# A change to a kernel

A Trainium2 kernel in raw Bass. Each change is traced through the code before it is run; then its result is given, and at the end why.

## The inputs

From the reference program:

~~~python
D_MODEL = 2048
BATCH = 1
SEQ = 256
DEPTH = 1
HEAD_DIM = 128
N_HEADS = D_MODEL // HEAD_DIM
MIX_W = N_HEADS * HEAD_DIM
A_HEADS = 3 * N_HEADS // 8
C_HEADS = N_HEADS // 4
B_HEADS = N_HEADS - A_HEADS - C_HEADS
A_W = A_HEADS * HEAD_DIM
B_W = B_HEADS * HEAD_DIM
C_W = C_HEADS * HEAD_DIM
DIL_PATTERNS = ((128, 1), (512, 4), (2048, 16))
BAND_BLK = 128
NSA_KV = 2
NSA_GROUP = B_HEADS // NSA_KV
KV_W = NSA_KV * HEAD_DIM
CMP_LEN = 32
CMP_STRIDE = 16
SLC_LEN = 64
SLC_TOPN = 8
NSA_WINDOW = 512
FORCE = 1e4
MOBA_BLK = 256
MOBA_TOPK = 3
GATHER_QBLK = 16
REL_BUCKETS = 32
REL_MAX_DIST = 1024
PEER_HEADS = 8
PEER_NKEYS = 128
PEER_EXPERTS = PEER_NKEYS * PEER_NKEYS
PEER_DQ = 256
PEER_TOPK = 16
PEER_TOKBLK = 128
PLE_DIM = 256
EPS = 1e-6
PROJ_SPLITS = (A_W, A_W, A_W, B_W, KV_W, KV_W, KV_W, KV_W, KV_W, KV_W, 3 * B_HEADS, C_W, C_W, C_W)
PROJ_COLS = sum(PROJ_SPLITS)
PROJ_BOUNDS = tuple(int(c) for c in np.cumsum(PROJ_SPLITS)[:-1])
_drawn_inputs = setup_inputs
def setup_inputs(seed: int = 0) -> dict:
    key = jax.random.key(seed)
    k = jax.random.split(key, 20)
    f32 = jnp.float32
    def nrm(kk, shape, scale):
        return jax.random.normal(kk, shape, f32) * scale
    return {
        'x': nrm(k[0], (BATCH, SEQ, D_MODEL), 1.0),
        'p': nrm(k[1], (DEPTH, BATCH, SEQ, PLE_DIM), 1.0),
        'ln_mix': 1.0 + nrm(k[2], (DEPTH, D_MODEL), 0.02),
        'w_in': nrm(k[3], (DEPTH, D_MODEL, PROJ_COLS), D_MODEL ** -0.5),
        'cmp_wk': nrm(k[4], (DEPTH, CMP_LEN, HEAD_DIM, HEAD_DIM), (CMP_LEN * HEAD_DIM) ** -0.5),
        'cmp_wv': nrm(k[5], (DEPTH, CMP_LEN, HEAD_DIM, HEAD_DIM), (CMP_LEN * HEAD_DIM) ** -0.5),
        'cmp_pos': nrm(k[6], (DEPTH, CMP_LEN, HEAD_DIM), 0.1),
        'out_norm': 1.0 + nrm(k[7], (DEPTH, MIX_W), 0.02),
        'w_out': nrm(k[8], (DEPTH, MIX_W, D_MODEL), MIX_W ** -0.5),
        'rel_bias': nrm(k[9], (REL_BUCKETS, N_HEADS), 0.5),
        'ln_ffn': 1.0 + nrm(k[10], (DEPTH, D_MODEL), 0.02),
        'peer_wq': nrm(k[11], (DEPTH, D_MODEL, PEER_HEADS * PEER_DQ), D_MODEL ** -0.5),
        'peer_keys': nrm(k[12], (DEPTH, PEER_HEADS, 2, PEER_NKEYS, PEER_DQ // 2), (PEER_DQ // 2) ** -0.5),
        'peer_u': nrm(k[13], (DEPTH, PEER_EXPERTS, D_MODEL), D_MODEL ** -0.5),
        'peer_v': nrm(k[14], (DEPTH, PEER_EXPERTS, D_MODEL), PEER_HEADS ** -0.5),
        'ln_ple': 1.0 + nrm(k[15], (DEPTH, D_MODEL), 0.02),
        'ple_gate': nrm(k[16], (DEPTH, D_MODEL, D_MODEL), D_MODEL ** -0.5),
        'ple_proj': nrm(k[17], (DEPTH, PLE_DIM, D_MODEL), PLE_DIM ** -0.5),
        'ln_final': 1.0 + nrm(k[18], (D_MODEL,), 0.02),
    }
def setup_inputs(seed=0):
    import zlib
    import numpy as np
    out = dict(_drawn_inputs(seed))
    spreads = {}
    factors = {'out_norm': 2.83, 'ln_ffn': 8.617, 'ln_ple': 64.0, 'ln_final': 8.126}
    for name, (base, spread) in spreads.items():
        noise = np.random.default_rng([zlib.crc32(name.encode()), seed]).standard_normal(out[name].shape)
        drawn = base * np.exp(spread * noise) if base else spread * noise
        out[name] = __import__('jax').numpy.asarray(drawn.astype(out[name].dtype))
    for name, factor in factors.items():
        out[name] = (out[name] * factor).astype(out[name].dtype)
    return out
~~~

## The kernel

This version passes the check below. Parts that the changes do not touch are left out, as marked.

~~~python
import math
import numpy as np
import concourse.bass as bass
from concourse import mybir
SEQ, D, HD = 256, 2048, 128
P = 128
TT = SEQ // P
KT = D // P
A_H, B_H, C_H, KV = 6, 6, 4, 2
NH = A_H + B_H + C_H
GROUP = B_H // KV
GATES = 3 * B_H
CMP_LEN, CMP_STRIDE = 32, 16
NCMP = (SEQ - CMP_LEN) // CMP_STRIDE + 1
NCMP0 = (P - CMP_LEN) // CMP_STRIDE + 1
PEER_H, NKEYS, TOPK = 8, 128, 16
PLE = 256
BUCKETS, MAX_DIST = 32, 1024
# ... lines 19 to 26 left out
QC = VW + KV
KCC, VCC = QC + C_H, QC + 2 * C_H
UNITS = VCC + C_H
GATE_COL = QC * P
V_UNITS = [*range(VA, VA + A_H), *range(VS, VS + KV), *range(VW, VW + KV), *range(VCC, VCC + C_H)]
# ... lines 32 to 37 stand in the diff
    d = np.maximum(dist, 0)
    exact = BUCKETS // 2
    logd = np.log(np.maximum(d, 1).astype(np.float32) / np.float32(exact))
    large = exact + (logd / np.float32(math.log(MAX_DIST / exact)) * np.float32(BUCKETS - exact)).astype(np.int32)
    bucket = np.where(d < exact, d, np.clip(large, exact, BUCKETS - 1))
# ... lines 43 to 63 left out
class Steps:
    def __init__(self, eng, sem):
        self.eng, self.sem, self.n, self.base = eng, sem, 0, 0
    def did(self, ins):
        ins.then_inc(self.sem, 1)
        self.n += 1
    def wait(self):
        self.eng.wait_ge(self.sem, self.base + self.n)
    def wait_apart(self):
        self.wait()
        self.eng.nop(nofuse=True)
    def enter(self, turn, per_turn):
        self.before, self.per_turn = self.n, per_turn
        self.base, self.n = self.before + turn * per_turn, 0
    def leave(self, turns):
        assert self.n == self.per_turn, (self.n, self.per_turn)
        self.base, self.n = 0, self.before + turns * self.per_turn
def build(nc, x, p, ln_mix, w_in, cmp_wk, cmp_wv, cmp_pos, out_norm, w_out, rel_bias, ln_ffn, peer_wq,
          peer_keys, peer_u, peer_v, ln_ple, ple_gate, ple_proj, ln_final, table, out):
    fp32, f32r, i32, u32 = mybir.dt.float32, mybir.dt.float32r, mybir.dt.int32, mybir.dt.uint32
    ALU, ACT, AX = mybir.AluOpType, mybir.ActivationFunctionType, mybir.AxisListType
    base = -(-nc.sbuf_base // 64) * 64
# ... lines 86 to 179 stand in the diff
    const_ready = sem("const_ready")
    x_in, small_in, keys_in = sem("x_in"), sem("small_in"), sem("keys_in")
    wg_in, wcmp_in, pproj_in = sem("wg_in"), sem("wcmp_in"), sem("pproj_in")
    gain_in = sem("gain_in")
    norms = ["mix", "ffn", "ple", "fin"]
    norm_sq = {n: sem(f"{n}_squared") for n in norms}
    norm_root = {n: sem(f"{n}_root") for n in norms}
    norm_done = {n: sem(f"{n}_normed") for n in norms}
    tr_done = {n: sem(f"{n}_transposed") for n in norms[:3]}
# ... lines 189 to 193 left out
    lo_ready = {s: sem(f"{s}_wlo") for s in stages}
    mm_done = {s: sem(f"{s}_products") for s in stages}
    evac = {s: sem(f"{s}_evacuated") for s in stages}
    NG = {"in": UNITS * P // CHUNK_C, "out": D // CHUNK_C, "wq": D // CHUNK_C, "gate": D // CHUNK_C}
    small_tr, small_sb = sem("small_transposed"), sem("small_copied")
    r_mm, r_sb, r_out, bias_in = sem("r_mm"), sem("r_sb"), sem("r_out"), sem("bias_in")
    gate_hi, gate_lo, gate_mm, gate_sig = sem("gate_hi"), sem("gate_lo"), sem("gate_mm"), sem("gate_sig")
    xcmp_ready, cmp_mm, cmp_sb = sem("xcmp_ready"), sem("cmp_mm"), sem("cmp_sb")
    vt_mm, vt_sb = sem("vt_mm"), sem("vt_sb")
    s_score, s_biased, s_prob, s_diag = sem("scores_ready"), sem("biased"), sem("probs"), sem("diag_ready")
    s_pt, s_pts, s_pv, s_ot = sem("probs_transposed"), sem("probs_t_copied"), sem("pv_done"), sem("head_out")
    g_sq, g_sum, g_root, g_rstd = sem("group_squares"), sem("group_sums"), sem("group_root"), sem("group_rstd")
    y_ready, y_hi, y_lo = sem("y_ready"), sem("y_hi"), sem("y_lo")
    kt_mm, kt_sb, sc_mm, sc_sb = sem("keys_transposed"), sem("keys_copied"), sem("key_scores"), sem("key_scores_copied")
    routed, gate_exp = sem("experts_chosen"), sem("gate_exp")
# ... lines 209 to 214 stand in the diff
    NC_ = len(CALLS)
    HEAD_ORD = {}
    for c, call in enumerate(CALLS):
        if call[7]:
            HEAD_ORD[call[4]] = len(HEAD_ORD)
    LAST = {c: call[4] for c, call in enumerate(CALLS) if call[8]}
# ... lines 221 to 227 stand in the diff
    with block:
        @block.sync
        def _(sp):
            for tt in range(TT):
                sp.dma_start(hres[:, tt, :], x[0, tt * P:(tt + 1) * P, :]).then_inc(x_in, 16)
            sp.dma_start(gain[:, :], ln_mix[0:1, :].partition_broadcast(P)).then_inc(gain_in, 16)
            def stream(stage, ngroups, first_group, gap):
                w = weights_of(stage)
                cols = ngroups * CHUNK_C
                c0 = first_group * CHUNK_C + gap
                view = w[0, :, c0:c0 + cols].rearrange("(h k q) c -> q h k c", q=P, k=CHUNK_K)
                def turn(i, peeled):
                    for r in range(RING):
                        if not peeled:
                            sp.wait_ge(lo_ready[stage], (first_group // 2 + i) * RING + r - RING + 1)
                        col = (2 * i + r // 2) * CHUNK_C
                        sp.dma_start(raw[r][:, :, :], view[:, r % 2, :, bass.ds(col, CHUNK_C)])\
                            .then_inc(landed[stage][r], 16)
                start = 0
# ... lines 247 to 252 stand in the diff
            sp.dma_start(wg[:, :, :], w_in[0, :, GATE_COL:GATE_COL + GATES].rearrange("(k q) c -> q k c", q=P))\
                .then_inc(wg_in, 16)
            stream("in", (UNITS - QC) // 2, QC // 2, GATES)
            sp.wait_ge(mm_done["in"], 2 * NG["in"])
            sp.wait_ge(gate_mm, 1)
            for w, sb in ((cmp_wk, wcmp[0]), (cmp_wv, wcmp[1])):
                sp.dma_start(sb[:, :, :], w[0].rearrange("l d e -> d l e")).then_inc(wcmp_in, 16)
            sp.wait_ge(lo_ready["in"], 2 * NG["in"])
            stream("out", NG["out"], 0, 0)
            sp.wait_ge(s_biased, 2 * NC_)
            sp.dma_start(gain[:, :], ln_ffn[0:1, :].partition_broadcast(P)).then_inc(gain_in, 16)
            sp.wait_ge(y_lo, 3)
# ... lines 265 to 275 stand in the diff
            for tt in range(TT):
                sp.wait_ge(norm_done["fin"], tt + 1)
                sp.dma_start(out[0, tt * P:(tt + 1) * P, :], xn[:, tt, :]).then_inc(out_sem, 16)
            sp.wait_ge(out_sem, 16 * TT)
        @block.gpsimd
        def _(pool):
# ... lines 282 to 288 stand in the diff
                               pattern=[[-1, P]], channel_multiplier=1).then_inc(const_ready, 1)
            pool.affine_select(out=valid[:, :], in_=valid[:, :], compare_op=ALU.is_ge, fill=0.0,
                               base=-(CMP_LEN - 1), pattern=[[0, 1]], channel_multiplier=1).then_inc(const_ready, 1)
            pool.dma_start(tabl[:, NH:], table[:, NH:]).then_inc(small_in, 16)
            pool.dma_start(tabl[BUCKETS:, 0:NH], table[BUCKETS:, 0:NH]).then_inc(small_in, 16)
# ... lines 294 to 300 stand in the diff
            pool.wait_ge(tr_lo["mix"], 8)
            pool.wait_ge(tr_hi["mix"], 8)
            shift, heads = [RLEN - 1, P], [P * RLEN, NH]
            tile1 = bass.AP(tensor=rdram.tensor, offset=P - 1, ap=[shift, heads, [1, SEQ]])
            tile0 = bass.AP(tensor=rdram.tensor, offset=SEQ - 1, ap=[shift, heads, [1, P]])
            pool.dma_start(bias[:, :, P:RLEN], tile1).then_inc(bias_in, 16)
            pool.dma_start(bias[:, :, 0:P], tile0).then_inc(bias_in, 16)
            pool.wait_ge(evac["in"], VC // 2 + 1)
            pool.wait_ge(small_sb, 2)
            for kv, unit in ((0, KC), (1, VC)):
                for g in range(KV):
                    a = pr[:, unit + g, :]
                    win = bass.AP(tensor=a.tensor, offset=a.offset, ap=[a.ap[0], [1, CMP_LEN], [CMP_STRIDE, NCMP]])
                    pool.tensor_tensor(xcmp[:, kv, :, g, :], win, post[:, :, None].broadcast_to([P, CMP_LEN, NCMP]),
                                       ALU.add).then_inc(xcmp_ready, 1)
# ... lines 316 to 335 stand in the diff
                for tt in range(TT):
                    act.activation(xn[:, tt, :], hres[:, tt, :], ACT.Square, accum_out=ssq[:, tt:tt + 1])\
                        .then_inc(norm_sq[name], 1)
                act.wait_ge(norm_root[name], 1)
                act.activation(rstd[:, :], ssq[:, :], ACT.Sqrt).then_inc(norm_root[name], 1)
# ... lines 341 to 351 left out
            def run(stage, take):
                def turn(i, peeled):
# ... lines 354 to 434 left out
            def route_exp(turn, b, peeled):
                s = 2 * turn + b
                act.wait_ge(routed, s + 1)
                act.activation(gexp[b][:, :], best[:, :], ACT.Exp, bias=nbest[:, :], accum_out=gsum[b][:, :])\
                    .then_inc(gate_exp, 1)
            def gelu(turn, b):
                act.wait_ge(dots_ready, 2 * turn + b + 1)
                act.activation(gel[b][:, :], dots[b][:, :], ACT.Gelu).then_inc(gelu_ready, 1)
            route_exp(0, 0, True)
            for k in range(PLE // P):
                act.wait_ge(pt2_mm, k + 1)
                act.copy(ptt[:, k, :], bank[6 + k][:, 0:SEQ]).then_inc(pt2_sb, 1)
# ... lines 447 to 465 stand in the diff
                act.wait_ge(mm_done["gate"], 2 * group + 2)
                if not (isinstance(group, int) and group == 0):
                    act.wait_ge(ple_added, group)
                act.activation(sig[parity][:, :], bank[parity][:, :], ACT.Sigmoid).then_inc(evac["gate"], 1)
            run("gate", sigmoid_out)
            act.wait_ge(ple_added, NG["gate"])
            norm_sums("fin")
        @block.vector
        def _(dve):
# ... lines 475 to 588 left out
            def add_mixer(group, parity):
                dve.wait_ge(mm_done["out"], 2 * group + 2)
                cols = bass.ds(group * CHUNK_C, CHUNK_C)
# ... lines 592 to 595 left out
            dve.wait_ge(evac["out"], NG["out"])
            normed("ffn", 1)
            take_lo("ffn")
            run("wq", None)
            def route(s, b, peeled):
                if not peeled:
                    dve.wait_ge(gate_exp, s)
                st.did(dve.tensor_copy(s1[:, :, :], scores[:, bass.ds(s, 1), :, :].rearrange("p o c k -> p (o c) k")))
                st.wait_apart()
                for c in range(2):
                    st.did(dve.max(top[:, c, 0:8], s1[:, c, :]))
                st.wait_apart()
                for c in range(2):
                    st.did(dve.max_index(topi[:, c, 0:8], top[:, c, 0:8], s1[:, c, :]))
# ... lines 610 to 628 left out
                st.did(dve.max(best[:, 8:16], c2))
                st.wait_apart()
                st.did(dve.max_index(bestj[:, 8:16], best[:, 8:16], c2))
                st.wait()
# ... lines 633 to 688 stand in the diff
                dve.wait_ge(evac["gate"], group + 1)
                cols = bass.ds(group * CHUNK_C, CHUNK_C)
                g = sig[parity][:, :].rearrange("p (t c) -> p t c", t=TT)
                st.did(dve.tensor_tensor(g, g, pp[:, :, cols], ALU.mult))
                st.wait()
                dve.tensor_tensor(hres[:, :, cols], hres[:, :, cols], g, ALU.add).then_inc(ple_added, 1)
            def run_gate():
                stage = "gate"
# ... lines 697 to 705 left out
                with dve.Fori(1, NG[stage] // 2) as i:
                    st.enter(i - 1, 2)
                    split_lo(i, 0)
                    add_ple(2 * i - 1, 1)
                    split_lo(i, 1)
                    split_lo(i, 2)
                    add_ple(2 * i, 0)
# ... lines 713 to 719 stand in the diff
        def _(pe):
            def transposes(name):
                pe.wait_ge(norm_done[name], TT)
                for b in range(8):
# ... lines 724 to 726 left out
                    for a in range(4):
                        k = 4 * kb + a
                        last = pe.transpose(bank[2 + b % 4][:, a * P:(a + 1) * P], xn[:, tt, k * P:(k + 1) * P],
                                            ident[:, :])
                    last.then_inc(tr_done[name], 1)
            def chunk(stage, i, r, peeled):
# ... lines 733 to 737 left out
                for k in range(CHUNK_K):
                    kk = (r % 2) * CHUNK_K + k
                    for u in range(2):
                        cols = slice(u * P, (u + 1) * P)
                        start = r % 2 == 0 and k == 0 and u == 0
                        stop = r % 2 == 1 and k == CHUNK_K - 1
                        hi, lo = whi[r % 2], wlo[r % 2]
# ... lines 745 to 751 left out
                        for n, (a, b) in enumerate(parts):
                            last = pe.matmul(dst, a, b, start=start and n == 0, stop=stop and n == 2,
                                             skip_group_check=True)
                last.then_inc(mm_done[stage], 1)
            def run(stage):
                for r in range(RING):
                    chunk(stage, 0, r, True)
                with pe.Fori(1, NG[stage] // 2) as i:
                    for r in range(RING):
# ... lines 761 to 767 stand in the diff
            pe.wait_ge(tr_lo["mix"], 8)
            run("in")
            pe.wait_ge(gate_lo, 1)
            pe.wait_ge(r_sb, 1)
            for tt in range(TT):
                cols = slice(tt * P, (tt + 1) * P)
                for k in range(KT):
                    parts = [(xthi, wghi), (xthi, wglo), (xtlo, wghi)]
                    for n, (a, b) in enumerate(parts):
                        last = pe.matmul(bank[7][:, tt * GATES:(tt + 1) * GATES], a[:, k, cols], b[:, k, :],
                                         start=tt == 0 and k == 0 and n == 0, stop=k == KT - 1 and n == 2,
                                         skip_group_check=True)
            last.then_inc(gate_mm, 1)
            pe.wait_ge(evac["in"], NG["in"])
            for n in range(len(V_UNITS) // 2):
                if n >= 2:
                    pe.wait_ge(vt_sb, n - 1)
                for a in range(4):
                    u, tt = V_UNITS[2 * n + a // 2], a % 2
                    last = pe.transpose(bank[2 + n % 2][:, a * P:(a + 1) * P], pr[:, u, tt * P:(tt + 1) * P],
                                        ident[:, :])
                last.then_inc(vt_mm, 1)
            def score(c):
                q, k, _, _, _, kind, _, _, _ = CALLS[c]
# ... lines 792 to 855 left out
            for n, (a, b) in enumerate(GROUPS):
                pe.wait_ge(g_sq, n + 1)
                for h in range(a, b):
                    last = pe.matmul(bank[2 + n][:, 0:SEQ], ones[:, :], osq[:, h, :], start=h == a, stop=h == b - 1)
# ... lines 860 to 868 left out
            for n in range(4):
                if n >= 2:
                    pe.wait_ge(kt_sb, n - 1)
                for a in range(4):
                    last = pe.transpose(bank[2 + n % 2][:, a * P:(a + 1) * P], keys[:, 4 * n + a, :], ident[:, :])
                last.then_inc(kt_mm, 1)
            pe.wait_ge(kt_sb, 4)
            pe.wait_ge(evac["wq"], NG["wq"])
            for n in range(8):
                tt, h0 = n // 4, 2 * (n % 4)
                if n >= 2:
                    pe.wait_ge(sc_sb, n - 1)
                for a in range(4):
                    hc = 2 * h0 + a
# ... lines 883 to 888 stand in the diff
                last.then_inc(pt2_mm, 1)
            pe.wait_ge(pt2_sb, PLE // P)
            pe.wait_ge(pproj_in, 16)
            for n in range(8):
                tt, cb = n // 4, n % 4
                if n >= 2:
                    pe.wait_ge(pp_sb, n - 1)
                for k in range(PLE // P):
# ... lines 897 to 902 stand in the diff
NAMES = ["x", "p", "ln_mix", "w_in", "cmp_wk", "cmp_wv", "cmp_pos", "out_norm", "w_out", "rel_bias", "ln_ffn",
         "peer_wq", "peer_keys", "peer_u", "peer_v", "ln_ple", "ple_gate", "ple_proj", "ln_final"]
def kernel(**inputs):
    import concourse.bacc as bacc
# ... lines 907 to 919 left out
~~~

## The check

Each version is built for the chip and then run in the instruction-level simulator with its race detector on. The run must end, and the outputs must be finite and agree with the reference within bounds. A version can fail by a data race, a semaphore race, a deadlock, NaN or inf, wrong values, a read of memory that it has not written, or a refusal by the build. The simulator fills memory that was never written with NaN and refuses most reads of bytes that still belong to an earlier tile.

## Change 1, to the kernel above

~~~diff
--- before.py
+++ after.py
@@ -32,6 +32,13 @@
 CHUNK_K, CHUNK_C = 8, 256
 RING = 4
 GRING = 8
+SLOTS = PEER_H * TOPK
+QUARTERS = 4
+VCOL = D // QUARTERS
+VBLK = QUARTERS - 1
+VRING = 4
+VUNITS = 3
+TOKB = 4
 RLEN = 384
 def bias_table():
     dist = 255 - np.arange(RLEN)
@@ -86,94 +93,109 @@
     size = {fp32: 4, f32r: 4, i32: 4, u32: 4}
     def at(name, offset, shape, dt=fp32):
         return nc.alloc_sbuf_tensor_at(name, shape, dt, offset=base + offset)
-    cursor = [0]
-    def place(name, shape, dt=fp32):
-        o = cursor[0]
-        cursor[0] += -(-int(np.prod(shape[1:])) * size[dt] // 32) * 32
-        return at(name, o, shape, dt)
-    def mark():
-        return cursor[0]
+    def placer(start):
+        cursor = [start]
+        def place(name, shape, dt=fp32):
+            o = cursor[0]
+            cursor[0] += -(-int(np.prod(shape[1:])) * size[dt] // 32) * 32
+            return at(name, o, shape, dt)
+        return place, cursor
     KB = 1024
-    hres = place("hres", [P, TT, D])
-    o_xn = mark()
-    xn = place("xn", [P, TT, D])
-    gain = place("gain", [P, D])
-    bias = at("bias", o_xn, [P, NH, RLEN])
-    ident = place("ident", [P, P])
-    ones = place("ones", [P, P])
-    o_raw = mark()
-    raw = [place(f"raw{r}", [P, CHUNK_K, CHUNK_C]) for r in range(RING)]
-    o_split = mark()
-    whi = [place(f"whi{b}", [P, CHUNK_K, CHUNK_C], f32r) for b in range(2)]
-    wlo = [place(f"wlo{b}", [P, CHUNK_K, CHUNK_C], f32r) for b in range(2)]
-    o_xt = mark()
-    xthi = place("xthi", [P, KT, SEQ], f32r)
-    xtlo = place("xtlo", [P, KT, SEQ], f32r)
-    o_pr = mark()
-    pr = place("pr", [P, UNITS, SEQ])
-    ot = at("ot", o_split, [P, NH, SEQ])
-    o_att = o_split + 16 * KB
+    hres = at("hres", 0, [P, TT, D])
+    xn = at("xn", 16 * KB, [P, TT, D])
+    gain = at("gain", 32 * KB, [P, D])
+    bias = at("bias", 16 * KB, [P, NH, RLEN])
+    raw = [at(f"raw{r}", (40 + 8 * r) * KB, [P, CHUNK_K, CHUNK_C]) for r in range(RING)]
+    whi = [at(f"whi{b}", (72 + 8 * b) * KB, [P, CHUNK_K, CHUNK_C], f32r) for b in range(2)]
+    wlo = [at(f"wlo{b}", (88 + 8 * b) * KB, [P, CHUNK_K, CHUNK_C], f32r) for b in range(2)]
+    xthi = at("xthi", 104 * KB, [P, KT, SEQ], f32r)
+    xtlo = at("xtlo", 120 * KB, [P, KT, SEQ], f32r)
+    pr = at("pr", 136 * KB, [P, UNITS, SEQ])
+    ot = at("ot", 72 * KB, [P, NH, SEQ])
+    o_att = 88 * KB
     sc = [at(f"sc{b}", o_att + b * 1536, [P, RLEN]) for b in range(2)]
     pb = [at(f"pb{b}", o_att + 3072 + b * 1536, [P, RLEN]) for b in range(3)]
     pts = [at(f"pts{b}", o_att + 7680 + b * 1536, [P, RLEN]) for b in range(2)]
     diag = [at(f"diag{b}", o_att + 10752 + b * 1024, [P, TT, P]) for b in range(2)]
-    wcmp = [at("wk_cmp", o_xt, [P, CMP_LEN, HD]), at("wv_cmp", o_xt + 16 * KB, [P, CMP_LEN, HD])]
-    osq = at("osq", o_pr, [P, NH, SEQ])
-    orms = at("orms", o_pr + 16 * KB, [P, 3, SEQ])
-    ysc = at("ysc", o_pr + 20 * KB, [P, NH, SEQ])
-    qt = at("qt", o_pr, [P, 2 * PEER_H, SEQ])
-    scores = at("scores", o_pr + 16 * KB, [P, TT * PEER_H, 2, NKEYS])
-    keys = at("keys", o_pr + 32 * KB, [P, 2 * PEER_H, HD])
-    keyst = at("keyst", o_pr + 40 * KB, [P, 2 * PEER_H, NKEYS])
-    rows = [at(f"rows{r}", o_split + r * 8 * KB, [P, D]) for r in range(GRING)]
-    pproj = at("pproj", o_pr + 32 * KB, [P, PLE // P, D])
-    pp = at("pp", o_pr, [P, TT, D])
-    sig = [at(f"sig{b}", o_pr + 16 * KB + b * 2 * KB, [P, TT * CHUNK_C]) for b in range(2)]
-    o_xcmp = mark()
+    wcmp = [at("wk_cmp", 104 * KB, [P, CMP_LEN, HD]), at("wv_cmp", 120 * KB, [P, CMP_LEN, HD])]
+    osq = at("osq", 136 * KB, [P, NH, SEQ])
+    orms = at("orms", 152 * KB, [P, 3, SEQ])
+    ysc = at("ysc", 156 * KB, [P, NH, SEQ])
+    qt = at("qt", 136 * KB, [P, 2 * PEER_H, SEQ])
+    keyst = at("keyst", 152 * KB, [P, 2 * PEER_H, NKEYS])
+    scores = at("scores", 160 * KB, [P, TT * PEER_H, 2, NKEYS])
+    keys = at("keys", 176 * KB, [P, 2 * PEER_H, HD])
+    pproj = at("pproj", 40 * KB, [P, PLE // P, D])
+    pp_made = at("pp_made", 56 * KB, [P, TT, D])
+    ptile = at("ptile", 72 * KB, [P, TT, PLE])
+    ptt = at("ptt", 74 * KB, [P, PLE // P, SEQ])
+    spread = at("spread", 32 * KB, [P, TT, NKEYS, P])
+    rows = [at(f"rows{r}", (96 + 8 * r) * KB, [P, D]) for r in range(GRING)]
+    o_spread = [190 * KB, 160 * KB]
+    tsl = [at(f"tsl{t}", o_spread[t] + 8 * KB, [P, 3, P]) for t in range(TT)]
+    hot1 = [[at(f"hot1_{t}_{b}", o_spread[t] + 2 * b * KB, [P, TOKB, NKEYS]) for b in range(2)] for t in range(TT)]
+    hot2 = [[at(f"hot2_{t}_{b}", o_spread[t] + (4 + 2 * b) * KB, [P, TOKB, NKEYS]) for b in range(2)]
+            for t in range(TT)]
+    vraw = [at(f"vraw{r}", (176 + 6 * r) * KB, [P, VBLK * VCOL]) for r in range(VRING)]
+    vhi = [at(f"vhi{b}", (160 + 2 * b) * KB, [P, VCOL], f32r) for b in range(VUNITS)]
+    vlo = [at(f"vlo{b}", (166 + 2 * b) * KB, [P, VCOL], f32r) for b in range(VUNITS)]
+    chi = [at(f"chi{b}", (172 + b) * KB, [P, TT, P], f32r) for b in range(2)]
+    clo = [at(f"clo{b}", (174 + b) * KB, [P, TT, P], f32r) for b in range(2)]
+    vrow = [at(f"vrow{r}", (16 + 2 * r) * KB, [P, VCOL]) for r in range(GRING)]
+    pp = at("pp", 136 * KB, [P, TT, D])
+    sig = [at(f"sig{b}", (152 + 2 * b) * KB, [P, TT * CHUNK_C]) for b in range(2)]
+    place, cursor = placer(184 * KB)
     xcmp = place("xcmp", [P, 2, CMP_LEN, KV, NCMP])
     kct = place("kct", [P, KV, NCMP])
-    vcm = place("vcm", [P, KV, HD])
     wg = place("wg", [P, KT, GATES])
     wghi = place("wghi", [P, KT, GATES], f32r)
     wglo = place("wglo", [P, KT, GATES], f32r)
     gates = place("gates", [P, TT, GATES])
-    ptile = place("ptile", [P, TT, PLE])
-    ptt = place("ptt", [P, PLE // P, SEQ])
-    posn = place("posn", [CMP_LEN, HD])
+    rvec = place("rvec", [NH, RLEN])
+    tabl = place("tabl", [BUCKETS + 2, NH + RLEN])
+    vcm = place("vcm", [P, KV, HD])
+    assert cursor[0] <= 200 * KB, cursor[0]
+    place, cursor = placer(184 * KB)
+    s1 = place("s1", [P, 2, NKEYS])
+    s2 = place("s2", [P, 2, NKEYS])
+    cand = place("cand", [P, TOPK, TOPK])
+    cand2 = place("cand2", [P, TOPK, TOPK])
+    pick = place("pick", [P, TOPK, TOPK])
+    assert cursor[0] <= 190 * KB
+    place, cursor = placer(200 * KB)
+    ident = place("ident", [P, P])
+    ones = place("ones", [P, P])
+    posn = at("posn", 200 * KB + 1024, [CMP_LEN, HD])
+    ongn = at("ongn", 200 * KB + 1536, [NH, HD])
+    slot_idx = place("slot_idx", [P, 2, TT * SLOTS])
+    slot_row = place("slot_row", [P, TT * SLOTS], i32)
+    slot_coef = place("slot_coef", [P, TT * SLOTS])
     post = place("post", [P, CMP_LEN])
-    ongn = place("ongn", [NH, HD])
     ongt = place("ongt", [P, NH])
-    tabl = place("tabl", [BUCKETS + 2, NH + RLEN])
-    rvec = place("rvec", [NH, RLEN])
     valid = place("valid", [P, 1])
     ssq = place("ssq", [P, TT])
     rstd = place("rstd", [P, TT])
     negmax = [place(f"negmax{b}", [P, TT]) for b in range(2)]
     zsum = [place(f"zsum{b}", [P, TT]) for b in range(2)]
     rz = [place(f"rz{b}", [P, TT]) for b in range(2)]
-    s1 = at("s1", o_xcmp + 0 * KB, [P, 2, NKEYS])
-    s2 = at("s2", o_xcmp + 1 * KB, [P, 2, NKEYS])
     top = place("top", [P, 2, TOPK])
     topi = place("topi", [P, 2, TOPK], u32)
     topf = place("topf", [P, 2, TOPK])
-    cand = at("cand", o_xcmp + 2 * KB, [P, TOPK, TOPK])
-    cand2 = at("cand2", o_xcmp + 3 * KB, [P, TOPK, TOPK])
     best = place("best", [P, TOPK])
     bestj = place("bestj", [P, TOPK], u32)
     bidx = place("bidx", [P, 2, TOPK], u32)
-    pick = at("pick", o_xcmp + 4 * KB, [P, TOPK, TOPK])
-    pair = place("pair", [P, 2, TOPK])
-    iota = place("iota", [P, TOPK])
     nbest = place("nbest", [P, 1])
+    iota = place("iota", [P, NKEYS])
     expert = [place(f"expert{b}", [P, TOPK], i32) for b in range(2)]
     gsum = [place(f"gsum{b}", [P, 1]) for b in range(2)]
     gexp = [place(f"gexp{b}", [P, TOPK]) for b in range(2)]
     dots = [place(f"dots{b}", [P, TOPK]) for b in range(2)]
     gel = [place(f"gel{b}", [P, TOPK]) for b in range(2)]
-    coef = [place(f"coef{b}", [P, TOPK]) for b in range(2)]
+    vidx = [place(f"vidx{r}", [P, 1], i32) for r in range(GRING)]
     assert base + cursor[0] <= nc.sbuf_usable_end, (base + cursor[0], nc.sbuf_usable_end)
     bank = [nc.alloc_psum_tensor(f"bank{b}", [P, 512], fp32) for b in range(8)]
     rdram = nc.dram_tensor("bias_by_distance", (NH, P, RLEN), fp32, kind="Internal").ap()
+    ppdram = nc.dram_tensor("p_projected", (P, TT, D), fp32, kind="Internal").ap()
     def sem(name):
         return nc.alloc_semaphore(name)
     dve_step, pool_step = sem("dve_step"), sem("pool_step")
@@ -209,6 +231,15 @@
     fetched = [sem(f"rows_fetched{r}") for r in range(GRING)]
     eaten = sem("rows_used")
     dots_ready, gelu_ready, peer_done = sem("dots_ready"), sem("gelu_ready"), sem("peer_done")
+    tsl_mm, tsl_sb = [[sem(f"{n}{t}") for t in range(TT)] for n in ("slots_transposed", "slots_copied")]
+    hot_ready, spread_mm, spread_sb = [[sem(f"{n}{t}") for t in range(TT)]
+                                       for n in ("one_hots", "spread_products", "spread_copied")]
+    v_landed = [sem(f"v_landed{r}") for r in range(VRING)]
+    chi_ready, clo_ready, vhi_ready, vlo_ready = sem("chi_ready"), sem("clo_ready"), sem("vhi_ready"), sem("vlo_ready")
+    v_mm = sem("v_products")
+    vidx_ready, v_used = sem("vidx_ready"), sem("v_rows_used")
+    v_fetched = [sem(f"v_rows_fetched{r}") for r in range(GRING)]
+    coef_ready, pp_out, pp_in, p_in = sem("coef_ready"), sem("pp_out"), sem("pp_in"), sem("p_in")
     pt2_mm, pt2_sb, pp_mm, pp_sb = sem("p_transposed"), sem("p_copied"), sem("pp_mm"), sem("pp_sb")
     ple_added, out_sem = sem("ple_added"), sem("out_written")
     CALLS = calls()
@@ -221,7 +252,10 @@
     GROUPS = [(0, A_H), (A_H, A_H + B_H), (A_H + B_H, NH)]
     PEER_STEPS = TT * PEER_H
     PAIRS = PEER_STEPS // 2
-    GET = 2 * TOPK
+    HALF = PAIRS // TT
+    SPREADS = P // TOKB
+    PER_STEP = SPREADS // PEER_H
+    TURNS = NKEYS // VRING
     def weights_of(stage):
         return {"in": w_in, "out": w_out, "wq": peer_wq, "gate": ple_gate}[stage]
     block = nc.Block()
@@ -247,6 +281,9 @@
                 if first_group == 0:
                     turn(0, True)
                     start = 1
+                if stage == "gate":
+                    sp.wait_ge(pp_out, 16)
+                    sp.dma_start(pp[:, :, :], ppdram).then_inc(pp_in, 16)
                 with sp.Fori(start, ngroups // 2) as i:
                     turn(i, False)
             stream("in", QC // 2, 0, 0)
@@ -265,11 +302,25 @@
             sp.dma_start(keys[:, :, :], peer_keys[0].rearrange("h c k d -> k (h c) d")).then_inc(keys_in, 16)
             sp.wait_ge(lo_ready["out"], 2 * NG["out"])
             stream("wq", NG["wq"], 0, 0)
-            sp.wait_ge(norm_done["ffn"], TT)
+            sp.wait_ge(mm_done["wq"], 2 * NG["wq"])
+            sp.dma_start(ptile[:, :, :], p[0, 0].rearrange("(t q) c -> q t c", q=P)).then_inc(p_in, 16)
+            sp.dma_start(pproj[:, :, :], ple_proj[0].rearrange("(k q) c -> q k c", q=P)).then_inc(pproj_in, 16)
+            sp.wait_ge(pp_sb, 8)
+            sp.dma_start(ppdram, pp_made[:, :, :]).then_inc(pp_out, 16)
+            sp.wait_ge(routed, PEER_STEPS)
+            sp.wait_ge(spread_sb[0], SPREADS)
+            vview = peer_v[0].rearrange("(c q) d -> q c d", q=P)
+            def v_turn(i, peeled):
+                for r in range(VRING):
+                    if not peeled:
+                        sp.wait_ge(vlo_ready, (VRING * i + r - VRING + 1) * VBLK)
+                    sp.dma_start(vraw[r][:, :], vview[:, bass.ds(VRING * i + r, 1), 0:VBLK * VCOL]
+                                 .rearrange("q o d -> q (o d)")).then_inc(v_landed[r], 16)
+            v_turn(0, True)
+            with sp.Fori(1, TURNS) as i:
+                v_turn(i, False)
+            sp.wait_ge(clo_ready, NKEYS)
             sp.dma_start(gain[:, :], ln_ple[0:1, :].partition_broadcast(P)).then_inc(gain_in, 16)
-            sp.wait_ge(sc_mm, PEER_STEPS // 2)
-            sp.dma_start(pproj[:, :, :], ple_proj[0].rearrange("(k q) c -> q k c", q=P)).then_inc(pproj_in, 16)
-            sp.wait_ge(lo_ready["wq"], 2 * NG["wq"])
             stream("gate", NG["gate"], 0, 0)
             sp.wait_ge(norm_done["ple"], TT)
             sp.dma_start(gain[:, :], ln_final[None, :].partition_broadcast(P)).then_inc(gain_in, 16)
@@ -282,7 +333,7 @@
             pool.memset(ident[:, :], 0.0).then_inc(pool_step, 1)
             pool.memset(valid[:, :], 1.0).then_inc(pool_step, 1)
             pool.memset(ones[:, :], 1.0).then_inc(const_ready, 1)
-            pool.iota(iota[:, :], [[1, TOPK]], base=0, channel_multiplier=0,
+            pool.iota(iota[:, :], [[1, NKEYS]], base=0, channel_multiplier=0,
                       allow_small_or_imprecise_dtypes=True).then_inc(const_ready, 1)
             pool.wait_ge(pool_step, 2)
             pool.affine_select(out=ident[:, :], in_=ident[:, :], compare_op=ALU.not_equal, fill=1.0, base=0,
@@ -294,7 +345,6 @@
             pool.dma_start(tabl[0:BUCKETS, 0:NH], rel_bias).then_inc(small_in, 16)
             pool.dma_start(posn[:, :], cmp_pos[0]).then_inc(small_in, 16)
             pool.dma_start(ongn[:, :], out_norm[0].rearrange("(h d) -> h d", d=HD)).then_inc(small_in, 16)
-            pool.dma_start(ptile[:, :, :], p[0, 0].rearrange("(t q) c -> q t c", q=P)).then_inc(small_in, 16)
             pool.wait_ge(r_sb, 1)
             pool.dma_start(rdram, rvec[:, None, :].broadcast_to([NH, P, RLEN])).then_inc(r_out, 16)
             pool.wait_ge(r_out, 16)
@@ -316,20 +366,33 @@
             def fetch(pairs, peeled):
                 for b in range(2):
                     pool.wait_ge(routed, pairs * 2 + b + 1)
-                    for n in range(GET):
-                        slot = n % GRING
-                        if not (peeled and b == 0 and n < GRING):
-                            pool.wait_ge(eaten, (pairs * 2 + b) * GET + n - GRING + 1)
+                    for k in range(TOPK):
+                        slot = k % GRING
+                        if not (peeled and b == 0 and k < GRING):
+                            pool.wait_ge(eaten, (pairs * 2 + b) * TOPK + k - GRING + 1)
                         pool.nop(nofuse=True)
-                        src = peer_u if n < TOPK else peer_v
-                        k = n % TOPK
-                        pool.indirect_dma_start(rows[slot][:, :], None, src[0],
+                        pool.indirect_dma_start(rows[slot][:, :], None, peer_u[0],
                                                 bass.IndirectOffsetOnAxis(ap=expert[b][:, k:k + 1], axis=0))\
                             .then_inc(fetched[slot], 16)
-            pool.wait_ge(mm_done["wq"], 2 * NG["wq"])
+            pool.wait_ge(sc_mm, PEER_STEPS // 2)
             fetch(0, True)
             with pool.Fori(1, PAIRS) as i:
                 fetch(i, False)
+            quarters = peer_v[0].rearrange("e (f c) -> (e f) c", f=QUARTERS)
+            def v_fetch(i, peeled):
+                for r in range(GRING):
+                    if not peeled:
+                        pool.wait_ge(v_used, GRING * i + r - GRING + 1)
+                    pool.tensor_copy(vidx[r][:, :], slot_row[:, bass.ds(GRING * i + r, 1)]).then_inc(vidx_ready, 1)
+                    pool.wait_ge(vidx_ready, GRING * i + r + 1)
+                    pool.nop(nofuse=True)
+                    pool.indirect_dma_start(vrow[r][:, :], None, quarters,
+                                            bass.IndirectOffsetOnAxis(ap=vidx[r][:, :], axis=0))\
+                        .then_inc(v_fetched[r], 16)
+            pool.wait_ge(eaten, PEER_STEPS * TOPK)
+            v_fetch(0, True)
+            with pool.Fori(1, TURNS) as i:
+                v_fetch(i, False)
         @block.scalar
         def _(act):
             def norm_sums(name):
@@ -447,19 +510,50 @@
             for n in range(8):
                 act.wait_ge(pp_mm, n + 1)
                 tt, cb = n // 4, n % 4
-                act.copy(pp[:, tt, cb * 512:(cb + 1) * 512], bank[2 + n % 2][:, :]).then_inc(pp_sb, 1)
-            def peer(i, last):
-                gelu_first(i)
-                if not last:
-                    route_exp(i + 1, 0, False)
-                gelu(i, 1)
-            def gelu_first(i):
-                route_exp(i, 1, False)
-                gelu(i, 0)
-            with act.Fori(0, PAIRS - 1) as i:
-                peer(i, False)
-            peer(PAIRS - 1, True)
-            act.wait_ge(peer_done, TT)
+                act.copy(pp_made[:, tt, cb * 512:(cb + 1) * 512], bank[2 + n % 2][:, :]).then_inc(pp_sb, 1)
+            def take_spread(tt, q, m):
+                act.wait_ge(spread_mm[tt], q + 1)
+                act.copy(spread[:, tt, :, bass.ds(TOKB * q, TOKB)].rearrange("p i t -> p t i"),
+                         bank[6 + m % 2][:, :].rearrange("p (t i) -> p t i", t=TOKB)).then_inc(spread_sb[tt], 1)
+            def peer(i, spreading, last):
+                for b in range(2):
+                    if b == 0 or not last:
+                        route_exp(i + b, 1 - b, False)
+                    if spreading:
+                        for m in range(PER_STEP):
+                            take_spread(0, (2 * (i - HALF) + b) * PER_STEP + m, m)
+                    gelu(i, b)
+            with act.Fori(0, HALF) as i:
+                peer(i, False, False)
+            act.wait_ge(tsl_mm[0], 1)
+            act.copy(tsl[0][:, :, :], bank[5][:, 0:3 * P].rearrange("p (a t) -> p a t", a=3)).then_inc(tsl_sb[0], 1)
+            act.wait_ge(pp_out, 16)
+            peer(HALF, True, False)
+            with act.Fori(HALF + 1, PAIRS - 1) as i:
+                peer(i, True, False)
+            peer(PAIRS - 1, True, True)
+            act.wait_ge(tsl_mm[1], 1)
+            act.copy(tsl[1][:, :, :], bank[5][:, 0:3 * P].rearrange("p (a t) -> p a t", a=3)).then_inc(tsl_sb[1], 1)
+            with act.Fori(0, SPREADS // 2) as i:
+                for m in range(2):
+                    take_spread(1, 2 * i + m, m)
+            act.wait_ge(spread_sb[1], SPREADS)
+            def v_halves(i, peeled):
+                for r in range(VRING):
+                    c = VRING * i + r
+                    if not (peeled and r < 2):
+                        act.wait_ge(v_mm, VBLK * (c - 1))
+                    act.copy(chi[r % 2][:, :, :], spread[:, :, bass.ds(c, 1), :].rearrange("p a o t -> p a (o t)"))\
+                        .then_inc(chi_ready, 1)
+                    act.wait_ge(v_landed[r], 16 * (i + 1))
+                    for b in range(VBLK):
+                        if not (peeled and r == 0):
+                            act.wait_ge(v_mm, VBLK * c + b - VUNITS + 1)
+                        act.copy(vhi[b][:, :], vraw[r][:, b * VCOL:(b + 1) * VCOL]).then_inc(vhi_ready, 1)
+            v_halves(0, True)
+            with act.Fori(1, TURNS) as i:
+                v_halves(i, False)
+            act.wait_ge(peer_done, TT * VBLK)
             norm_sums("ple")
             take_hi("ple")
             def sigmoid_out(group, parity):
@@ -633,56 +727,102 @@
                 st.did(dve.tensor_scalar(bidx[:, 0, :], bestj[:, :], 4, None, ALU.logical_shift_right))
                 st.did(dve.tensor_scalar(bidx[:, 1, :], bestj[:, :], TOPK - 1, None, ALU.bitwise_and))
                 st.wait()
+                slots = bass.ds(s * TOPK, TOPK)
                 for c in range(2):
                     st.did(dve.tensor_tensor(pick[:, :, :], bidx[:, c, :, None].broadcast_to([P, TOPK, TOPK]),
-                                             iota[:, None, :].broadcast_to([P, TOPK, TOPK]), ALU.is_equal))
+                                             iota[:, None, 0:TOPK].broadcast_to([P, TOPK, TOPK]), ALU.is_equal))
                     st.wait()
                     st.did(dve.tensor_tensor(pick[:, :, :], pick[:, :, :],
                                              topf[:, c, None, :].broadcast_to([P, TOPK, TOPK]), ALU.mult))
                     st.wait()
-                    st.did(dve.tensor_reduce(pair[:, c, :], pick[:, :, :], AX.X, ALU.add))
+                    st.did(dve.tensor_reduce(slot_idx[:, c, slots], pick[:, :, :], AX.X, ALU.add))
                     st.wait()
-                dve.scalar_tensor_tensor(out=expert[b][:, :], in0=pair[:, 0, :], scalar=float(NKEYS),
-                                         in1=pair[:, 1, :], op0=ALU.mult, op1=ALU.add).then_inc(routed, 1)
-            ROUTE_STEPS = 1 + 2 + 4 + 2 + 3 + 2 + 3 + 1 + 1 + 2 + 6
-            def use_rows(turn, b, tt):
+                dve.scalar_tensor_tensor(out=expert[b][:, :], in0=slot_idx[:, 0, slots], scalar=float(NKEYS),
+                                         in1=slot_idx[:, 1, slots], op0=ALU.mult, op1=ALU.add).then_inc(routed, 1)
+                dve.wait_ge(routed, s + 1)
+                st.did(dve.tensor_scalar(slot_row[:, slots], expert[b][:, :], float(QUARTERS), float(QUARTERS - 1),
+                                         ALU.mult, ALU.add))
+            ROUTE_STEPS = 1 + 2 + 4 + 2 + 3 + 2 + 3 + 1 + 1 + 2 + 6 + 1
+            def one_hots(tt, q, m, peeled):
+                if not (peeled and m < 2):
+                    dve.wait_ge(spread_mm[tt], q - 1)
+                for a in range(TOKB):
+                    t = TOKB * q + a
+                    dve.tensor_scalar(hot1[tt][m % 2][:, a, :], iota[:, :], tsl[tt][:, 0, bass.ds(t, 1)], None,
+                                      ALU.is_equal).then_inc(hot_ready[tt], 1)
+                    dve.tensor_scalar(hot2[tt][m % 2][:, a, :], iota[:, :], tsl[tt][:, 1, bass.ds(t, 1)],
+                                      tsl[tt][:, 2, bass.ds(t, 1)], ALU.is_equal, ALU.mult).then_inc(hot_ready[tt], 1)
+            def use_rows(turn, b, tt, spread_q, peeled):
                 s = 2 * turn + b
-                def row(n):
-                    dve.wait_ge(fetched[n % GRING], (s * (GET // GRING) + n // GRING + 1) * 16)
-                    return rows[n % GRING]
                 for k in range(TOPK):
-                    r = row(k)
+                    dve.wait_ge(fetched[k % GRING], (s * (TOPK // GRING) + k // GRING + 1) * 16)
+                    r = rows[k % GRING]
                     dve.scalar_tensor_tensor(out=r[:, :], in0=r[:, :], scalar=1.0, in1=xn[:, tt, :], op0=ALU.mult,
                                              op1=ALU.mult, accum_out=dots[b][:, k:k + 1]).then_inc(eaten, 1)
-                dve.wait_ge(eaten, s * GET + TOPK)
+                    if spread_q is not None and k % (TOPK // PER_STEP) == TOPK // PER_STEP - 1:
+                        m = k // (TOPK // PER_STEP)
+                        one_hots(0, spread_q + m, m, peeled and b == 0)
+                dve.wait_ge(eaten, (s + 1) * TOPK)
                 dve.wait_ge(gate_exp, s + 1)
                 dve.reciprocal(gsum[b][:, :], gsum[b][:, :]).then_inc(dots_ready, 1)
                 dve.wait_ge(gelu_ready, s + 1)
-                st.did(dve.scalar_tensor_tensor(out=coef[b][:, :], in0=gel[b][:, :], scalar=gsum[b][:, :],
-                                                in1=gexp[b][:, :], op0=ALU.mult, op1=ALU.mult))
-                st.wait()
-                for k in range(TOPK):
-                    r = row(TOPK + k)
-                    dve.scalar_tensor_tensor(out=hres[:, tt, :], in0=r[:, :], scalar=coef[b][:, k:k + 1],
-                                             in1=hres[:, tt, :], op0=ALU.mult, op1=ALU.add).then_inc(eaten, 1)
-                    dve.wait_ge(eaten, s * GET + TOPK + k + 1)
-            def peer_pair(i, tt, last):
-                route(2 * i + 1, 1, False)
-                use_rows(i, 0, tt)
-                if not last:
-                    route(2 * i + 2, 0, False)
-                use_rows(i, 1, tt)
+                dve.scalar_tensor_tensor(out=slot_coef[:, bass.ds(s * TOPK, TOPK)], in0=gel[b][:, :],
+                                         scalar=gsum[b][:, :], in1=gexp[b][:, :], op0=ALU.mult, op1=ALU.mult)\
+                    .then_inc(coef_ready, 1)
+            def peer_pair(i, tt, last=False, peeled=False):
+                for b in range(2):
+                    if b == 0 or not last:
+                        route(2 * i + 1 + b, 1 - b, False)
+                    q = (2 * (i - HALF) + b) * PER_STEP if tt else None
+                    use_rows(i, b, tt, q, peeled)
             dve.wait_ge(sc_sb, 8)
             route(0, 0, True)
-            half = PAIRS // TT
+            with dve.Fori(0, HALF) as i:
+                st.enter(i, 2 * ROUTE_STEPS)
+                peer_pair(i, 0)
+            st.leave(HALF)
+            dve.wait_ge(tsl_sb[0], 1)
+            peer_pair(HALF, 1, peeled=True)
+            with dve.Fori(HALF + 1, PAIRS - 1) as i:
+                st.enter(i - HALF - 1, 2 * ROUTE_STEPS)
+                peer_pair(i, 1)
+            st.leave(PAIRS - 1 - HALF - 1)
+            peer_pair(PAIRS - 1, 1, last=True)
+            dve.wait_ge(tsl_sb[1], 1)
+            for m in range(2):
+                one_hots(1, m, m, True)
+            with dve.Fori(1, SPREADS // 2) as i:
+                for m in range(2):
+                    one_hots(1, 2 * i + m, m, False)
+            def v_turn(i, tt, peeled):
+                for r in range(VRING):
+                    c = VRING * i + r
+                    dve.wait_ge(chi_ready, c + 1)
+                    dve.tensor_tensor(clo[r % 2][:, :, :], spread[:, :, bass.ds(c, 1), :].rearrange("p a o t -> p a (o t)"),
+                                      chi[r % 2][:, :, :].bitcast(fp32), ALU.subtract).then_inc(clo_ready, 1)
+                    for b in range(VBLK):
+                        dve.wait_ge(vhi_ready, VBLK * c + b + 1)
+                        dve.tensor_tensor(vlo[b][:, :], vraw[r][:, b * VCOL:(b + 1) * VCOL],
+                                          vhi[b][:, :].bitcast(fp32), ALU.subtract).then_inc(vlo_ready, 1)
+                    for n in (2 * r, 2 * r + 1):
+                        dve.wait_ge(v_fetched[n], 16 * (i + 1))
+                        if not (peeled and n == 0):
+                            dve.wait_ge(v_used, GRING * i + n)
+                        cols = hres[:, tt, VBLK * VCOL:D]
+                        dve.scalar_tensor_tensor(out=cols, in0=vrow[n][:, :], scalar=slot_coef[:, bass.ds(GRING * i + n, 1)],
+                                                 in1=cols, op0=ALU.mult, op1=ALU.add).then_inc(v_used, 1)
+            v_turn(0, 0, True)
+            with dve.Fori(1, TURNS // TT) as i:
+                v_turn(i, 0, False)
+            with dve.Fori(TURNS // TT, TURNS) as i:
+                v_turn(i, 1, False)
+            dve.wait_ge(v_used, TT * SLOTS)
+            dve.wait_ge(v_mm, NKEYS * VBLK)
             for tt in range(TT):
-                end = (tt + 1) * half - (1 if tt == TT - 1 else 0)
-                with dve.Fori(tt * half, end) as i:
-                    st.enter(i - tt * half, 2 * (ROUTE_STEPS + 1))
-                    peer_pair(i, tt, False)
-                st.leave(end - tt * half)
-            peer_pair(PAIRS - 1, TT - 1, True)
-            dve.nop().then_inc(peer_done, TT)
+                for b in range(VBLK):
+                    cols = hres[:, tt, b * VCOL:(b + 1) * VCOL]
+                    dve.tensor_tensor(cols, cols, bank[tt * VBLK + b][:, :], ALU.add).then_inc(peer_done, 1)
+            dve.wait_ge(peer_done, TT * VBLK)
             normed("ple", 2)
             take_lo("ple")
             def add_ple(group, parity):
@@ -713,7 +853,7 @@
                     split_lo(i, 3)
                 st.leave(NG[stage] // 2 - 1)
                 add_ple(NG[stage] - 1, 1)
-            dve.wait_ge(pp_sb, 8)
+            dve.wait_ge(pp_in, 16)
             run_gate()
             normed("fin", 3)
         @block.tensor
@@ -761,7 +901,7 @@
                         chunk(stage, i, r, False)
             pe.wait_ge(const_ready, 4)
             transposes("mix")
-            pe.wait_ge(small_in, 96)
+            pe.wait_ge(small_in, 80)
             pe.transpose(bank[6][:, 0:CMP_LEN], posn[:, :], ident[0:CMP_LEN, 0:CMP_LEN]).then_inc(small_tr, 1)
             pe.transpose(bank[6][:, CMP_LEN:CMP_LEN + NH], ongn[:, :], ident[0:NH, 0:NH]).then_inc(small_tr, 1)
             pe.matmul(bank[7][0:NH, 0:RLEN], tabl[:, 0:NH], tabl[:, NH:], start=True, stop=True).then_inc(r_mm, 1)
@@ -883,6 +1023,7 @@
                     last = pe.matmul(bank[4 + n % 2][:, a * P:(a + 1) * P], qt[:, hc, tt * P:(tt + 1) * P],
                                      keyst[:, hc, :], start=True, stop=True)
                 last.then_inc(sc_mm, 1)
+            pe.wait_ge(p_in, 16)
             for k in range(PLE // P):
                 for tt in range(TT):
                     last = pe.transpose(bank[6 + k][:, tt * P:(tt + 1) * P], ptile[:, tt, k * P:(k + 1) * P], ident[:, :])
@@ -897,6 +1038,45 @@
                     last = pe.matmul(bank[2 + n % 2][:, :], ptt[:, k, tt * P:(tt + 1) * P],
                                      pproj[:, k, cb * 512:(cb + 1) * 512], start=k == 0, stop=k == PLE // P - 1)
                 last.then_inc(pp_mm, 1)
+            def transpose_slots(tt):
+                pe.wait_ge(coef_ready, (tt + 1) * PEER_H)
+                cols = slice(tt * SLOTS, (tt + 1) * SLOTS)
+                for a, src in enumerate((slot_idx[:, 0, cols], slot_idx[:, 1, cols], slot_coef[:, cols])):
+                    last = pe.transpose(bank[5][:, a * P:(a + 1) * P], src, ident[:, :])
+                last.then_inc(tsl_mm[tt], 1)
+            def spread_group(tt, q, m, peeled):
+                pe.wait_ge(hot_ready[tt], 2 * TOKB * (q + 1))
+                if not peeled:
+                    pe.wait_ge(spread_sb[tt], q - 1)
+                for a in range(TOKB):
+                    last = pe.matmul(bank[6 + m][:, a * P:(a + 1) * P], hot2[tt][m][:, a, :], hot1[tt][m][:, a, :],
+                                     start=True, stop=True)
+                last.then_inc(spread_mm[tt], 1)
+            for tt in range(TT):
+                transpose_slots(tt)
+                for m in range(2):
+                    spread_group(tt, m, m, True)
+                with pe.Fori(1, SPREADS // 2) as i:
+                    for m in range(2):
+                        spread_group(tt, 2 * i + m, m, False)
+            def v_products(i, first=False, final=False):
+                for r in range(VRING):
+                    c = VRING * i + r
+                    pe.wait_ge(clo_ready, c + 1)
+                    for b in range(VBLK):
+                        pe.wait_ge(vlo_ready, VBLK * c + b + 1)
+                        for tt in range(TT):
+                            hi, lo = chi[r % 2][:, tt, :], clo[r % 2][:, tt, :]
+                            for n, (x1, x2) in enumerate(((hi, vhi[b]), (hi, vlo[b]), (lo, vhi[b]))):
+                                last = pe.matmul(bank[tt * VBLK + b][:, :], x1, x2[:, :],
+                                                 start=first and r == 0 and n == 0,
+                                                 stop=final and r == VRING - 1 and n == 2, skip_group_check=True)
+                        last.then_inc(v_mm, 1)
+            pe.wait_ge(spread_sb[1], SPREADS)
+            v_products(0, first=True)
+            with pe.Fori(1, TURNS - 1) as i:
+                v_products(i)
+            v_products(TURNS - 1, final=True)
             transposes("ple")
             pe.wait_ge(tr_lo["ple"], 8)
             run("gate")
~~~

### Trace

1. The hunks in order.
 - Constants: SLOTS 128, VCOL 512, VBLK 3, VRING 4, VUNITS 3, TOKB 4.
 - Layout: fixed SBUF offsets, with `spread`, `tsl`, `hot1/2`, `vraw`, `vhi/vlo`, `chi/clo`, `vrow`, `pp_made`, `slot_*`, `vidx` and DRAM `ppdram` added.
 - Semaphores: `tsl_*`, `hot_ready`, `spread_*`, `v_*`, `chi/clo/vhi/vlo_ready`, `vidx_ready`, `coef_ready`, `pp_out/pp_in/p_in`.
 - SP: p, pproj and the pp round trip, the `vraw` stream, a later ln_ple gain load.
 - Pool: iota of 128, ptile load moved away, u-only fetch, last-quarter v gather.
 - ACT: `take_spread`, `tsl` copies, `v_halves`.
 - DVE: `slot_row`, one-hots, `slot_coef`, `v_turn`, final adds.
 - PE: `small_in` 80, `p_in`, slot transposes (bank 5), spreads (banks 6, 7), v products (banks 0-5).

2. Space. The tail starts at 200 KB: ident and ones 1024 B, `slot_idx` 2048, `slot_row` 1024, `slot_coef` 1024, giving 209920. Then post 128, ongt 64, valid 32, ssq to rz 256, top/topi/topf 384, best, bestj and bidx 256, nbest 32, iota 512, expert 128, gsum 64, gexp, dots and gel 384, vidx 256: 2496. The cursor ends at 212416. The old layout sums to 185 KB + 22752 = 212192. Growth is 224 B. The Trainium skill gives about 208 KB usable, 212992 B, which leaves 576 B for `base`, whose value is not printed. The passing code bounds `base` only to 800 B, so a small risk stays. The middle placers: 184 KB + 15584 B is below 200 KB, and s1 to pick is 5 KB, below 190 KB.

3. Overlays before routing. `posn` and `ongn` lie in `slot_idx` and are transposed at the start, long before. `keys` at 176-184 KB covers pr units 40-47, dead by `y_lo`. `keyst` at 152 covers orms and ysc; the key transposes come behind the out products. `ptile` (72 KB) and `pproj` (40 KB) cover whi and raw; `sp.wait_ge(mm_done["wq"], 2 * NG["wq"])` means both halves were split and consumed. `rows` (96-160) cover wlo1, xthi, xtlo, qt, keyst; `pool.wait_ge(sc_mm, PEER_STEPS // 2)` follows every PE read of them. `small_in` is now five DMAs, 80, which matches; other waits on it, if any, stand in lines left out.

4. Does `spread` trample live data? Tile 0 is 32-96 KB: gain, pproj, pp_made, ptile, ptt. ACT has `act.wait_ge(pp_out, 16)` before the first take, and pp_out follows pp_sb 8, hence all PE reads. Tile 1 is 96-160 KB, the rows; ACT first waits `tsl_mm[1]`, from `coef_ready` 16, after the last `eaten`. Both are covered.

5. Routing steps. Per route `ROUTE_STEPS` gains one for `slot_row`; the old separate coef step goes, so `2*ROUTE_STEPS` per pair matches the assertion. Loops 0-3, peeled 4, loop 5-6 (`st.leave(2)`), peeled 7 with only route 15: sixteen routes with route 0. `slot_row` = 4e+3, and row 4e+3 of "(e f) c" is columns 1536-2047, as required. Could `expert[b]` be rewritten under a fetch? Route s+2 follows use_rows(s), which waited for all 16 fetches; fetched counts (2s+k//8+1)*16 match two uses per ring slot.

6. ACT/DVE reuse of gexp, gsum, gel, dots. route_exp(s+2) waits routed s+3, issued on DVE after the `slot_coef` of s. The Trainium skill says ScalarE and VectorE queues are strict FIFO, and these counts rely on in-order completion. gsum's reciprocal is followed by `gelu_ready`, which itself waits for `dots_ready`, so that RAW is fenced.

7. Spread for tile 0. coef_ready reaches 8 after pair 3; PE transposes into bank 5, ACT copies, DVE waits `tsl_sb[0]`. Pair 4, b=0: q=0..3 at k=3,7,11,15. q=0,1 are unwaited, q=2 waits spread_mm 1. PE q=0 needs hot_ready 8, q=2 needs spread_sb 1. ACT takes q after spread_mm q+1. Middle pair 5, b=1: q=12..15, waits 11..14. Last pair 7, b=1: 28..31. Is there a cycle? DVE at q needs only PE q-2, PE q needs ACT q-2, and ACT sits in takes before gelu without needing later DVE work than those one-hots. No cycle forms.

8. Meaning. The product is hot2.T @ hot1 = [j, i] for token t with coefficient; the bank "p (t i)" goes to spread[j, tt, i, t]. The v view "(c q) d" has q = low key j and c = high key i, agreeing with e = i*128+j. Columns of `tsl` are tokens and partitions are slots. Every token column 0..127 is written for both tiles. Duplicates sum.

9. Tile 1 spread. hot[1] and tsl[1] at 160-169.5 KB overlay scores, last read in route 15, before coef_ready 16. Bank 6/7 peeled reuse: hot_ready[1] follows `tsl_sb[1]`, which follows ACT's tile-0 takes in FIFO. Bank 5 rewrite: tile-0 groups needed tsl_sb[0]. Ordered.

10. v stream. vraw (176-200 KB) covers keys, s1..pick, hot[0], tsl[0]; SP waits routed 16 and spread_sb[0] 32, so those readers are finished. vhi/vlo/chi/clo (160-176) cover hot[1] and tsl[1]; ACT waits spread_sb[1] 32. Trips: c=0 free; c=2 waits v_mm 3 (c=0 done) for chi[0]; vhi[b] at c=1 waits v_mm b+1, unit (0,b). c=127 waits 378. DVE's clo and vlo writes follow chi_ready and vhi_ready and inherit those guards. SP refill at i=1, r=0 waits vlo_ready 3. PE at (c,b) needs clo c+1 and vlo 3c+b+1, always earlier on DVE than what DVE awaits from it. Starts occur once per bank 0-5, and each bank holds one accumulation group.

11. Gather. vrow covers xn; Pool waits eaten 256. vidx[r] refill waits v_used, which follows v_fetched; copy, own semaphore, nop, DMA. 32 turns of 8 are 256 slots; turns 0-15 add into tile 0. Successive hres adds wait v_used. slot_coef's reader is behind tsl_sb[1], hence coef_ready 16. The adds wait v_mm 384 and touch disjoint columns; ACT waits peer_done 6.

12. Gate stage. gain, raw and pp are loaded after clo_ready 128, when spread is dead; ppdram is read after pp_out 16, and DVE waits pp_in. vrow is dead before the xn writes by peer_done. Closed.

13. Operand legality. `.rearrange("q o d -> q (o d)")` merges a one-element o whose stride is 262144 with 1536 columns; the size-1 dim makes it addressable, though the builder's rule is unseen. Pointer scalars with register offsets (`tsl`, `slot_coef`) are new. Both `tsl` scalars are fp32, as the shared dtype requires. Indices up to 65535 stay exact in fp32.

14. Weighing. No race, cycle or wrong index was found. The leftovers are builder matters: the 576 B margin and the dynamic operands. The riskiest access is `spread` over rows and pproj, closed by `act.wait_ge(pp_out, 16)` and the coef_ready chain. The forecast is a pass.

Verdict before the run: it passes the check (chance of passing: 77 in 100).

### Result

The version passed the check.

## Why change 1 passed

A near version failed with a data race:

~~~text
RaceCondition: Single-core race (core 0)
READ(spread_87) without proper synchronization with prior op WRITE(spread_87) which is Activation instruction #369, but this READ is only synchronized with Activation instructions through #368.
Prior Instruction I-1852 : ACT TensorCopy out=[dt.float32@spread_87_set:R[Activation_tmp_1859][[32768, 128], [1, 4], [128, 128]]] in=[dt.float32@bank6_set:[[512, 128], [1, 512]]]  update:S[spread_copied1]++1
Current Instruction I-1875 : ACT TensorCopy out=[dt.float32r@chi0_116_set:[[256, 128], [1, 256]]] in=[dt.float32@spread_87_set:[[32768, 128], [16384, 2], [1, 128]]]  update:S[chi_ready]++1
~~~

From that version to this one:

~~~diff
--- before.py
+++ after.py
@@ -538,4 +538,5 @@
                 for m in range(2):
                     take_spread(1, 2 * i + m, m)
+            act.wait_ge(spread_sb[1], SPREADS)
             def v_halves(i, peeled):
                 for r in range(VRING):
@@ -694,5 +695,4 @@
                 if not peeled:
                     dve.wait_ge(gate_exp, s)
-                st.wait()
                 st.did(dve.tensor_copy(s1[:, :, :], scores[:, bass.ds(s, 1), :, :].rearrange("p o c k -> p (o c) k")))
                 st.wait_apart()
~~~

The easiest break is ACT reading its own writes. `take_spread(1, ...)` writes `spread`, and the first `v_halves` turn copies `spread[:, :, bass.ds(c, 1), :]` into `chi`. In the peeled turn, r=0 has no `v_mm` wait before that copy. Only `act.wait_ge(spread_sb[1], SPREADS)` stands between them.

The near version lacks that line. Its message names exactly this pair: I-1852, an ACT copy from bank6 into `spread`, update `spread_copied1`, and I-1875, an ACT copy into `chi0`, synchronized only through #368. That agrees with the remaining waits. PE's group 31 waits `spread_sb[1]` at 30, which covers groups 0 to 29, and ACT waits `spread_mm[1]` at 32. So group 30 (even, bank6) is likely #369. Group 31 would be open too.

The rule comes from the message: order on ACT's queue alone does not put an earlier write before a later read of the same bytes. The skill's VectorE page says the same for a same-engine read-after-write and reports a stale ScalarE accumulator read. The removed `st.wait()` in `route` plays no part in this message.

On a chip. No chip run of this version is shown, and a pass in the simulator leaves that open.

The trace in hindsight. The forecast was right. The recounts hold: cursor 212416 against 212192 before, 16 routes, waits 11 to 14 in pair 5, `v_mm` 378 at c=127, 384 at the end.

The gap is in the reasons. Step 10 cites "ACT waits spread_sb[1] 32" only for the overlay of `vhi`, `vlo`, `chi` and `clo` on `hot[1]` and `tsl[1]`; no step asks whether ACT may read the `spread` it has just written, and step 14 ranks another pair of accesses as riskiest, closed by `pp_out` and the `coef_ready` chain. Steps 6 and 9 lean on ScalarE and VectorE order only to put writes behind earlier reads, through the semaphore of a later instruction, and the near message does not contradict that; it shows that ACT's order is not enough for ACT's own read after a write.

The result settles the doubts over the 576 B margin and the dynamic operands in steps 2, 13 and 14. Step 3 left open whether other `small_in` waits stand in lines left out.

To carry over. When a change makes an engine read a buffer that the same engine filled in a preceding loop, find the wait that covers the last writes before the first read; here pipelining waits through PE reached only 30 of 32.
